# A change to a kernel

A Trainium2 kernel in Tile. Each change is traced through the code before it is run; then its result is given, and at the end why.

## The inputs

From the reference program:

~~~python
D_MODEL = 1024
BATCH = 1
SEQ = 256
DEPTH = 1
DEC_BATCH = 8
DEC_SEQ = 4
PAST_LEN = 2048
PAGE_SIZE = 128
N_META = 16
D_FF = 2816
CONV_A_WIDTH = 3
D_CONV_A = D_MODEL
SSM_EXPAND = 2
D_SSM = SSM_EXPAND * D_MODEL
SSM_HEAD_DIM = 64
SSM_HEADS = D_SSM // SSM_HEAD_DIM
SSM_GROUPS = 4
HEADS_PER_GROUP = SSM_HEADS // SSM_GROUPS
SSM_STATE = 128
SSM_CONV_WIDTH = 4
SSM_CHUNK = 128
D_XBC = D_SSM + 2 * SSM_GROUPS * SSM_STATE
PROJ_SPLITS = (D_CONV_A, D_CONV_A, D_CONV_A, D_SSM, D_XBC, SSM_HEADS, D_MODEL, D_MODEL)
D_IN_PROJ = 3 * D_CONV_A + D_SSM + D_XBC + SSM_HEADS + 2 * D_MODEL
EPS = 1e-6
kernel_name = "hybrid_shortconv_ssd_macaron_step"
_first_inputs = setup_inputs
_narrow_inputs = setup_inputs
~~~

The reference program's inputs, by name, type and shape:

~~~text
x_prompt: float32 [1, 256, 1024]
x_sample: float32 [8, 4, 1024]
state_conv_a: float32 [1, 8, 2, 1024]
state_ssm_conv: float32 [1, 8, 3, 3072]
state_ssm: float32 [1, 8, 32, 64, 128]
meta_tokens: float32 [16, 1024]
norm_ffn1: float32 [1, 1024]
ffn1_w_gu: float32 [1, 1024, 5632]
ffn1_w_down: float32 [1, 2816, 1024]
norm_mix: float32 [1, 1024]
w_in: float32 [1, 1024, 10272]
conv_a_w: float32 [1, 3, 1024]
w_a_out: float32 [1, 1024, 1024]
ssm_conv_w: float32 [1, 4, 3072]
ssm_conv_b: float32 [1, 3072]
dt_bias: float32 [1, 32]
a_log: float32 [1, 32]
d_skip: float32 [1, 32]
ssm_norm_w: float32 [1, 2048]
w_b_out: float32 [1, 2048, 1024]
w_o: float32 [1, 1024, 1024]
norm_ffn2: float32 [1, 1024]
ffn2_w_gu: float32 [1, 1024, 5632]
ffn2_w_down: float32 [1, 2816, 1024]
norm_final: float32 [1024]
~~~

## The kernel

This version passes the check below. Parts that the changes do not touch are left out, as marked.

~~~python
from contextlib import ExitStack
import numpy as np
import concourse.bass as bass
import concourse.tile as tile
from concourse import mybir
from concourse._compat import with_exitstack
F32 = mybir.dt.float32
F32R = mybir.dt.float32r
AF = mybir.ActivationFunctionType
ALU = mybir.AluOpType
P = 128
D = 1024
DC = D // P
FF = 2816
FC = FF // P
NM = 16
NP = 256
NB = 8
NT = 4
S0 = NM + NP
T = S0 + NB * NT
TM = T - NM
NL = 16
TL = S0 - NL
H = 32
HD = 64
G = 4
XC = 16
XBC = XC + 2 * G
# ... lines 30 to 32 left out
AHEAD = {"1": 2, "2": 1}
# ... lines 34 to 41 left out
V_AW = V_CB + XBC
V_DS = V_AW + 3 * DC
# ... lines 44 to 46 left out
NV = V_AL + H
C_ID, C_TRI, C_GT, C_ONE, C_GTM, C_ONEM, C_GTS, C_TRIS, C_BM, C_MC, C_EPS, C_EPSG, C_MEAN, C_MEANG = (
    0, 128, 256, 384, 512, 640, 768, 896, 928, 936, 937, 938, 940, 1068)
NCONST = 1196
# ... lines 51 to 53 left out
        before = [(ph, m, k) for ph, m in group for k in range(nk - 1)]
# ... lines 55 to 98 left out
def tile_step(ctx: ExitStack, tc: tile.TileContext, wst: bass.AP, xT: bass.AP, vec: bass.AP,
# ... lines 100 to 102 left out
    te, act, dve, pool = nc.tensor, nc.scalar, nc.vector, nc.gpsimd
    wp = ctx.enter_context(tc.tile_pool(name="wp", bufs=3, reuse_waits="tile"))
    pp = ctx.enter_context(tc.tile_pool(name="pp", bufs=1, reuse_waits="tile"))
    psm = ctx.enter_context(tc.tile_pool(name="psm", bufs=4, space=bass.MemoryType.PSUM, reuse_waits="tile"))
    pss = ctx.enter_context(tc.tile_pool(name="pss", bufs=4, space=bass.MemoryType.PSUM, reuse_waits="tile"))
    dram = ctx.enter_context(tc.tile_pool(name="dram", bufs=1, space=bass.MemoryType.DRAM))
    def opened(side, name):
        st = ExitStack()
        return st, st.enter_context(tc.tile_pool(name=name, bufs=1, side=side, reuse_waits="tile"))
    h_st, hp = opened("right", "hp1")
    h = hp.tile([P, DC, T], F32, name="h")
    V = pp.tile([P, NV], F32, name="V")
    VN = pp.tile([P, V_CW], F32, name="VN")
    K = pp.tile([P, NCONST], F32, name="K")
# ... lines 117 to 121 left out
    ident = K[:, C_ID:C_ID + P]
# ... lines 123 to 162 left out
    def run_due(force=False):
        while True:
            ready = [d for d in due if force or d[0] <= clock["t"]]
# ... lines 166 to 182 left out
    operands = {}
# ... lines 184 to 187 left out
    def drive(ph_stop=None, m_stop=None):
        i = clock["i"]
        while i < len(PROGRAM):
# ... lines 191 to 193 left out
            if e[0] == "mm":
                _, ph, m, k, first, last = e
# ... lines 196 to 200 left out
                c0, c1 = spans[ph]
                if first:
                    pl, tag = (pss, "s") if ph in ("g1", "u1") and m == AHEAD["1"] else (psm, "m")
# ... lines 204 to 207 left out
                xh, xl = operands[ph](m, k)
# ... lines 209 to 217 left out
            else:
                _, ph, m = e
                c0, c1 = spans[ph]
# ... lines 221 to 226 left out
        ps = pss.tile([P, 512], F32, name=name + "_ss", tag="s")[:, :r.shape[-1]]
        for j, q in enumerate(sqs):
            te.matmul(ps, lhsT=K[:, mean:mean + P], rhs=q, start=j == 0, stop=j == len(sqs) - 1)
        act.activation(t, ps, AF.Abs_reciprocal_sqrt, scale=-1.0, bias=K[:, eps:eps + 1])
# ... lines 231 to 233 left out
    def scaled_splits(name, pl, tag, chunks, x, r, hi, lo, w):
        prev = []
        def low():
# ... lines 237 to 240 left out
        def one(k):
# ... lines 242 to 250 left out
        act.activation(hi, x, AF.Copy, scale=w)
        dve.scalar_tensor_tensor(out=lo, in0=x, scalar=w, in1=hi.bitcast(F32),
                                 op0=ALU.mult, op1=ALU.subtract)
    class Norm:
        def __init__(self, name, v0, c0, pl, split=True):
            self.name, self.v, self.c0, self.n, self.pl = name, v0, c0, T - c0, pl
            self.split = split
            self.r = rr[:, :self.n]
            self.acc = pl.tile([P, self.n], F32, name=name + "_acc", tag="nacc")
            if split:
                self.raw = [pl.tile([P, DC, self.n], F32R, name=name + q, tag="nraw" + q) for q in "hl"]
# ... lines 262 to 290 left out
    def ffn(i, norm, fp, hook, parts=None):
        c0, n = norm.c0, norm.n
# ... lines 293 to 340 left out
        te.matmul(wps, lhsT=warm[:, 0:P], rhs=warm, start=True, stop=True)
# ... lines 342 to 345 left out
        ps = [c for c in cuts(u) if c[0] // (KT * P) == k % 2]
# ... lines 347 to 365 left out
    mix_st, mp = opened("left", "mix")
    nmx.finish()
    nmx.scaled()
    xs = mp.tile([P, XBC, T], F32, name="xs")
# ... lines 370 to 373 left out
    def ytile(name, dt):
        return mp.tile([P, XC, TM], dt, name=name, tag="ytile")
# ... lines 376 to 388 left out
    def ev_x(m, ps):
# ... lines 390 to 392 left out
        act.activation(sb[:, :, 3:7], blocks(ps, S0, NT), AF.Copy)
        pool.tensor_copy(sb[:, :, 0:3], hs_t[:, m])
        c = xp.tile([P, CW], F32, name=f"cv{m}", tag="cv", bufs=4)
        pair.append((m, b, c))
        if len(pair) < 2:
            return
        for m, b, c in pair:
            act.activation(c[:, :CN], b[:, 0:CN], AF.Copy, scale=vcol(V_CW + 4 * m))
        for q in range(1, 4):
            for m, b, c in pair:
                dve.scalar_tensor_tensor(out=c[:, :CN], in0=b[:, q:q + CN], scalar=vcol(V_CW + 4 * m + q),
                                         in1=c[:, :CN], op0=ALU.mult, op1=ALU.add)
        for m, b, c in pair:
            pool.tensor_copy(ocs[:, m], tails(b, S0, 7, 3))
        both = list(pair)
        pair.clear()
        cb.append(cb.pop(0))
        cb.append(cb.pop(0))
        def last():
            for m, b, c in both:
                bias = vcol(V_CB + m)
                act.activation(xs[:, m, 0:S0], c[:, 0:S0], AF.Silu, bias=bias)
                act.activation(blocks(xs[:, m, :], S0, NT), blocks(c, 3 + S0, 7)[:, :, 0:NT], AF.Silu, bias=bias)
            ssd.bc = ssd.bc or both[1][0] == 1
        after(1, last)
    acs = {}
    def ev_ac(m, ps):
        t = mp.tile([P, TM + 2], F32, name=f"act{m}", tag="act", bufs=2)
        act.activation(t, ps, AF.Copy)
        acs[m] = t
    def ev_ah(m, ps):
        b = ab[m % 2]
        t = acs.pop(m)
# ... lines 426 to 428 left out
        dve.tensor_tensor(out=sb[:, :, 2:6], in0=blocks(ps, 2 + NP, NT), in1=blocks(t, 2 + NP, NT), op=ALU.mult)
        pool.tensor_copy(oca[:, m], tails(b, NP, 6, 2))
        c = mp.tile([P, AW], F32, name=f"cva{m}", tag="cv", bufs=2)
        w = [vcol(V_AW + 3 * m + q) for q in range(3)]
        act.activation(c[:, :AN], b[:, 0:AN], AF.Copy, scale=w[0])
        for q in range(1, 3):
            dve.scalar_tensor_tensor(out=c[:, :AN], in0=b[:, q:q + AN], scalar=w[q], in1=c[:, :AN],
                                     op0=ALU.mult, op1=ALU.add)
        acs[m] = c
    def ev_ab(m, ps):
        c = acs.pop(m)
        t = mp.tile([P, TM], F32, name=f"yat{m}", tag="act", bufs=2)
        dve.tensor_tensor(out=t[:, 0:NP], in0=ps[:, 0:NP], in1=c[:, 0:NP], op=ALU.mult)
        dve.tensor_tensor(out=blocks(t, NP, NT), in0=blocks(ps, NP, NT),
                          in1=blocks(c, 2 + NP, 6)[:, :, 0:NT], op=ALU.mult)
        act.activation(ya[0][:, m, :], t, AF.Copy)
        dve.tensor_tensor(out=ya[1][:, m, :], in0=t, in1=ya[0][:, m, :].bitcast(F32), op=ALU.subtract)
    gt = {}
    def ev_ga(m, ps):
        if m < nraw:
            t = mp.tile([P, TM], F32, name=f"gar{m}", tag="act", bufs=2)
            dve.tensor_tensor(out=t, in0=ps, in1=nmx.r[:, NM:], op=ALU.mult)
            ps = t
        act.activation(yas[:, m, :], ps, AF.Tanh, scale=0.5)
    def ev_gb(m, ps):
        gt[m] = yp.tile([P, TM], F32, name=f"gb{m}", tag="gb", bufs=DC)
        act.activation(gt[m], ps, AF.Tanh, scale=0.5)
    def ev_ya(m, ps):
        dve.scalar_tensor_tensor(out=yas[:, m, :], in0=yas[:, m, :], scalar=1.0, in1=ps,
                                 op0=ALU.add, op1=ALU.mult)
# ... lines 459 to 461 left out
    spans.update({"x": (0, T), "dt": (0, T), "ac": (NM - 2, T), "ah": (NM - 2, T), "ab": (NM, T),
                  "ga": (NM, T), "ya": (NM, T), "z": (NM, T), "gb": (NM, T), "yb": (NM, T), "wo": (NM, T)})
# ... lines 464 to 466 left out
        operands[ph] = op
    operands["ya"] = lambda m, k: (ya[0][:, k, :], ya[1][:, k, :])
    drive("dt")
    run_due(True)
    hd = dram.tile([P, DC, T], F32, name="hd")
    nc.sync.dma_start(hd, h)
    raw_st.close()
    h_st.close()
    x_st, xp = opened("left", "xphase")
    cb = [xp.tile([P, 3 + S0 + NB * 7 + 4], F32, name=f"cb{i}") for i in range(4)]
    hs_t = xp.tile([P, XBC, NB, 3], F32, name="hist")
    ocs = xp.tile([P, XBC, NB + 1, 3], F32, name="ocs")
# ... lines 479 to 485 stand in the diff
    run_due(True)
    flush_side()
    nc.sync.dma_start(o_cs, ocs)
    x_st.close()
    ssd_st, ssd.sp = opened("right", "ssd")
    ssd.exps()
    done = {("z", g): 0 for g in range(G)}
    done.update({("y", g): 0 for g in range(G)})
    szt = []
    rg = {}
    def ready(what, g):
        done[what, g] += 1
        if done["z", g] < 4 or done["y", g] < 3:
            return
        acc = mp.tile([P, TM], F32, name=f"gacc{g}", tag="gacc")
        for m in range(4 * g, 4 * g + 4):
            y = xs[:, m, NM:]
            dve.tensor_tensor(out=y, in0=y, in1=szt[0][:, m, :], op=ALU.mult)
            q = acc if m % 4 == 0 else mp.tile([P, TM], F32, name=f"ysq{m}", tag="cv", bufs=2)
            act.activation(q, y, AF.Square)
            if m % 4:
                pool.tensor_tensor(out=acc, in0=acc, in1=q, op=ALU.add)
        rg[g] = szt[0][:, 4 * g, :]
        after(DEFER, lambda: rms(f"g{g}", [acc], C_MEANG, C_EPSG, rg[g], szt[0][:, 4 * g + 1, :]))
    def ev_z(m, ps):
        if not szt:
            szt.append(ytile("sz", F32))
        t = mp.tile([P, TM], F32, name=f"zt{m}", tag="act", bufs=2)
        act.activation(t, ps, AF.Tanh, scale=0.5)
        dve.scalar_tensor_tensor(out=szt[0][:, m, :], in0=t, scalar=1.0, in1=ps, op0=ALU.add, op1=ALU.mult)
        ready("z", m // 4)
    handlers["z"] = ev_z
    ssd.ready = lambda g: ready("y", g)
    side += [ssd.prompt(), ssd.sample()]
# ... lines 520 to 526 left out
    h = hp.tile([P, DC, T], F32, name="h2")
    nc.sync.dma_start(h, hd)
    yn_st, yp = opened("right", "yn")
    yn = [yp.tile([P, XC, TM], F32R, name="yn" + q) for q in "hl"]
    mgt = ytile("merged", F32R)
    mg = [mgt[:, 0:DC], mgt[:, DC:XC]]
    for g in range(G):
        scaled_splits(f"g{g}", yp, "sz", range(4 * g, 4 * g + 4), lambda k: xs[:, k, NM:], rg[g],
                      lambda k: yn[0][:, k, :], lambda k: yn[1][:, k, :], lambda k: vcol(V_SN + k))
    def ev_yb(m, ps):
        t = yp.tile([P, TM], F32, name=f"mg{m}", tag="sz", bufs=3)
        dve.scalar_tensor_tensor(out=t, in0=gt.pop(m), scalar=1.0, in1=ps, op0=ALU.add, op1=ALU.mult)
        dve.tensor_tensor(out=t, in0=t, in1=yas[:, m, :], op=ALU.add)
# ... lines 540 to 547 left out
    n2 = Norm("n2", V_N2, NM, rawp)
    def ev_wo(m, ps):
        dve.tensor_tensor(out=h[:, m, NM:], in0=ps, in1=h[:, m, NM:], op=ALU.add)
# ... lines 551 to 556 left out
    nf = Norm("nf", V_NF, NM, fp, split=False)
    hn = fp.tile([P, DC, TM], F32, name="hn")
    def last_chunk(m, a, b):
        nf.chunk(m, a, b)
        if b == TM:
            act.activation(hn[:, m, :], h[:, m, NM:], AF.Copy, scale=vcol(V_NF + m))
    halves = ((0, TM // 2), (TM // 2, TM))
    ffn("2", n2, fp, last_chunk, halves)
    drive()
    run_due(True)
    for a, b in halves:
        nf.finish(a, b)
    for i, (m0, m1) in enumerate(((0, 1), (1, 2), (2, 4), (4, 6), (6, DC))):
        o = hn[:, m0:m1, :]
        dve.tensor_tensor(out=o, in0=o, in1=nf.r.unsqueeze(1).to_broadcast([P, m1 - m0, TM]), op=ALU.mult)
        (nc.scalar if i % 2 else nc.sync).dma_start(o_y[:, m0:m1], o)
    f_st.close()
# ... lines 574 to 581 stand in the diff
        self.bc = False
        self.xl, self.yd = {}, {}
    def ps(self, tag="s", bufs=None):
        self.n += 1
        return self.pss.tile([P, 512], F32, name=f"sps{self.n}", tag=tag, bufs=bufs)
    def t(self, name, shape, bufs=1, dt=F32, tag=None):
        self.n += 1
        return self.sp.tile(shape, dt, name=f"{name}_{self.n}", tag=tag or name, bufs=bufs)
    def setup(self, psd, xp):
        nc, K, V = self.nc, self.K, self.V
        te, act, dve, pool = nc.tensor, nc.scalar, nc.vector, nc.gpsimd
        ident = K[:, C_ID:C_ID + P]
# ... lines 594 to 605 stand in the diff
        p = self.ps()
        for i in range(4):
            src = raw[:, i * P:(i + 1) * P] if i < 2 else reps[:, i - 2]
            te.transpose(p[:, i * P:(i + 1) * P], src, ident)
        yield
        x, s, q = (xp.tile([P, 4, H], F32, name="dt" + i) for i in "xsq")
        ee = xp.tile([P, 5, H], F32, name="dte")
        e, an = ee[:, 0:4], ee[:, 4]
        self.dt = dt = self.t("dtt", [P, 4, H])
        self.da = da = self.t("dta", [P, 4, H])
        def bc(t):
            return t.unsqueeze(1).to_broadcast([P, 4, H])
        dve.tensor_tensor(out=x, in0=p.rearrange("p (i c) -> p i c", i=4)[:, :, 0:H],
                          in1=bc(V[:, V_DTB:V_DTB + H]), op=ALU.add)
        dve.scalar_tensor_tensor(out=e, in0=x, scalar=-1.0, in1=x, op0=ALU.mult, op1=ALU.min)
        dve.tensor_copy(an, V[:, V_AL:V_AL + H])
        act.activation(ee, ee, AF.Exp)
        dve.tensor_scalar(out=s, in0=e, scalar1=2.0, scalar2=None, op0=ALU.add)
        dve.reciprocal(q, s)
        dve.tensor_tensor(out=s, in0=e, in1=q, op=ALU.mult)
        dve.tensor_tensor(out=e, in0=s, in1=s, op=ALU.mult)
        dve.tensor_scalar(out=q, in0=e, scalar1=1.0 / 15, scalar2=None, op0=ALU.mult)
        for c in (13, 11, 9, 7, 5, 3):
            dve.scalar_tensor_tensor(out=q, in0=q, scalar=1.0 / c, in1=e, op0=ALU.add, op1=ALU.mult)
        dve.scalar_tensor_tensor(out=q, in0=q, scalar=1.0, in1=s, op0=ALU.add, op1=ALU.mult)
        dve.tensor_scalar(out=q, in0=q, scalar1=2.0, scalar2=None, op0=ALU.mult)
        dve.scalar_tensor_tensor(out=dt, in0=x, scalar=0.0, in1=q, op0=ALU.max, op1=ALU.add)
        dve.scalar_tensor_tensor(out=da, in0=dt, scalar=-1.0, in1=bc(an), op0=ALU.mult, op1=ALU.mult)
# ... lines 634 to 665 stand in the diff
        act.activation(ct, q[:, NM:T + NL], AF.Copy)
        self.cd = self.dram.tile([H, NP], F32, name="cumd")
        self.cds = self.dram.tile([H, NX], F32, name="cumds")
        nc.sync.dma_start(self.cd, ct[:, 0:NP])
        nc.sync.dma_start(self.cds, ct[:, NP:])
        self.ms = self.t("ms", [NX, H, NX])
        nc.sync.dma_start(self.ms, self.cds.partition_broadcast(NX))
        cl = xp.tile([32, NB], F32, name="cuml")
        act.activation(cl, q[:, S0:T].rearrange("p (b t) -> p b t", t=NT)[:, :, NT - 1], AF.Copy)
        self.cdl = self.dram.tile([H, NB], F32, name="cumdl")
        nc.sync.dma_start(self.cdl, cl)
        self.dec = self.t("dec", [P, H, NB])
        nc.sync.dma_start(self.dec, self.cdl.partition_broadcast(P))
        self.ec = self.t("ec", [P, XC, NS])
        for half in range(2):
# ... lines 681 to 688 stand in the diff
        act.activation(mks[0:NS, 0:NS], K[0:NS, C_TRIS:C_TRIS + NS], AF.Copy)
        act.activation(mks[NS:NX, NS:NX], K[NS:NX, C_TRI + NS:C_TRI + NX], AF.Copy)
        yield
        while not self.bc:
            yield
        xs = self.xs
        bc = xp.tile([P, 2 * G, NX], F32, name="bcs")
        act.activation(bc[:, :, 0:NS], xs[:, XC:XBC, S0:T], AF.Copy)
        act.activation(bc[:, :, NS:NX], xs[:, XC:XBC, TL:S0], AF.Copy)
        yield
        p = self.ps()
        for g in range(G):
            te.matmul(p[0:NX, g * NX:(g + 1) * NX], lhsT=bc[:, g], rhs=bc[:, G + g], start=True, stop=True)
        self.cbs = self.t("cbs", [NX, G, NX], tag="gacc")
# ... lines 703 to 720 stand in the diff
        dve.tensor_scalar(out=self.ms, in0=self.ms, scalar1=0.0, scalar2=None, op0=ALU.min)
        yield
    def exps(self):
        act, dve = self.nc.scalar, self.nc.vector
        K, NX = self.K, NB * NT + NL
        er, ms = self.er, self.ms
        act.activation(er, er, AF.Exp)
        act.activation(ms, ms, AF.Exp)
        act.activation(self.ec, self.ec, AF.Exp)
        act.activation(self.dec, self.dec, AF.Exp)
# ... lines 731 to 752 stand in the diff
        ident = K[:, C_ID:C_ID + P]
        NH = 8
        tok = ((NM, P), (P, S0))
        col = ((0, P - NM), (P - NM, NP))
        NE = S0 - P
        box = {}
        def load(hg):
            if hg < NH:
                box["acb"] = self.t("acb", [P, 4, NP])
                nc.sync.dma_start(box["acb"], self.cd[4 * hg:4 * hg + 4, :].partition_broadcast(P))
        def group(g):
            p = self.ps()
            for c in range(2):
                te.matmul(p[:, slice(*col[c])], lhsT=xs[:, XC + g, c * P:(c + 1) * P],
                          rhs=xs[:, XC + G + g, slice(*tok[c])], start=True, stop=True)
            cbm = box["cbm"] = self.t("cbm", [P, NP])
            dve.tensor_tensor(out=cbm, in0=p[:, 0:NP], in1=self.mk, op=ALU.mult)
            yield
            p = self.ps()
            for c in range(2):
                te.transpose(p[:, c * P:(c + 1) * P], xs[:, XC + g, c * P:(c + 1) * P], ident)
            bt = box["bt"] = self.t("bt", [P, 2, P])
            act.activation(bt, p[:, 0:2 * P].rearrange("p (i n) -> p i n", i=2), AF.Copy)
            yield
        def tokens(hg):
            hs = slice(4 * hg, 4 * hg + 4)
            xd = box["xd", hg] = self.t("xd", [P, 2, 4, HD], bufs=2)
            xr = box["xr", hg] = self.t("xr", [P, 2, 4, HD])
            p = self.ps()
            for c in range(2):
                for j in range(2):
                    te.transpose(p[:, (2 * c + j) * P:(2 * c + j + 1) * P], xs[:, 2 * hg + j, c * P:(c + 1) * P],
                                 ident)
            pv = p.rearrange("p (c h d) -> p c h d", c=2, h=4)
            for o, f in ((xd, self.dt), (xr, self.dtr)):
                dve.tensor_tensor(out=o, in0=pv, op=ALU.mult,
                                  in1=f[:, 0:2, hs].unsqueeze(3).to_broadcast([P, 2, 4, HD]))
            yield
        def weights(hg):
            acb = box["acb"]
            w = box["w", hg] = self.t("w", [P, 4, NP])
            for j in range(4):
                for c in range(2):
                    t = slice(*col[c])
                    act.activation(w[:, j, t], acb[:, j, t], AF.Relu, scale=-1.0,
                                   bias=self.cum[:, c, 4 * hg + j:4 * hg + j + 1])
                if j % 2:
                    act.activation(w[:, j - 1:j + 1], w[:, j - 1:j + 1], AF.Exp, scale=-1.0)
                    yield
            eb = box["eb", hg] = self.t("eb", [P, 2, NE])
            for half in range(2):
                a = slice(64 * half, 64 * half + 64)
                act.activation(eb[a], acb[a].rearrange("p (j k) t -> p j k t", k=2)[:, :, half, slice(*col[1])], AF.Exp)
            dve.tensor_tensor(out=w, in0=w, in1=box["cbm"].unsqueeze(1).to_broadcast([P, 4, NP]), op=ALU.mult)
            load(hg + 1)
            yield
        def states(hg):
            hs = slice(4 * hg, 4 * hg + 4)
            g, q = divmod(hg, 2)
            while g not in self.xl:
                yield
            xr, bt = box.pop(("xr", hg)), box["bt"]
            h1, hf = self.t("h1", [P, 4, HD]), self.t("hf", [P, 4, HD], bufs=2, tag="tmp")
            box["h", hg] = h1
            p = self.ps()
# ... lines 818 to 824 stand in the diff
            dve.tensor_tensor(out=hf, in0=h1, op=ALU.mult,
                              in1=self.etot[:, hs].unsqueeze(2).to_broadcast([P, 4, HD]))
            dve.tensor_tensor(out=hf, in0=b.rearrange("p (h d) -> p h d", h=4), in1=hf, op=ALU.add)
            nc.sync.dma_start(self.o_hp[hg], hf.rearrange("p h d -> p (h d)"))
            yield
        def outputs(hg):
            g, q = divmod(hg, 2)
            while g not in self.yd:
                yield
            xd, w, eb, h1 = (box.pop((q, hg)) for q in ("xd", "w", "eb", "h"))
            py = self.ps()
            po = self.ps()
            for j in range(2):
                te.matmul(po[:, j * NE:(j + 1) * NE], lhsT=h1[:, 2 * j:2 * j + 2].rearrange("p h d -> p (h d)"),
                          rhs=xs[:, XC + G + g, P:S0], start=True, stop=True)
            for j in range(2):
                for c in range(2):
                    a, b = col[c]
                    for k in range(2):
                        te.matmul(py[64 * k:64 * k + 64, j * NP + a:j * NP + b],
                                  lhsT=xd[:, c, 2 * j + k], rhs=w[:, 2 * j + k, a:b], start=True, stop=True)
            t1 = self.t("t1", [P, 2, NE], bufs=2, tag="tmp")
            dve.tensor_tensor(out=t1, in0=po[:, 0:2 * NE].rearrange("p (j t) -> p j t", j=2), in1=eb, op=ALU.mult)
            yl = self.yd[g][:, 2 * q:2 * q + 2, NB * NT:]
            dve.tensor_tensor(out=t1[:, :, P:], in0=t1[:, :, P:], in1=yl, op=ALU.add)
            for j in range(2):
                y = xs[:, 2 * hg + j, NM:S0]
                m = V_DS + 2 * hg + j
                dve.scalar_tensor_tensor(out=y, in0=y, scalar=V[:, m:m + 1], in1=py[:, j * NP:(j + 1) * NP],
                                         op0=ALU.mult, op1=ALU.add)
            y = xs[:, 2 * hg:2 * hg + 2, P:S0]
            dve.tensor_tensor(out=y, in0=y, in1=t1, op=ALU.add)
            self.ready(g)
            yield
        load(0)
        yield from group(0)
        yield from tokens(0)
        yield from weights(0)
        for hg in range(NH):
            yield from states(hg)
            if hg + 1 < NH:
                yield from tokens(hg + 1)
                if hg % 2:
                    yield from group((hg + 1) // 2)
            yield from outputs(hg)
            if hg + 1 < NH:
                yield from weights(hg + 1)
    def sample(self):
        nc, K, V, xs = self.nc, self.K, self.V, self.xs
        te, act, dve, pool = nc.tensor, nc.scalar, nc.vector, nc.gpsimd
        ident = K[:, C_ID:C_ID + P]
        NS = NB * NT
        NX = NS + NL
        hts = {}
        def load(u):
            if u < 2 * G:
                hts[u] = self.t("h0", [P, 4, 512], bufs=3)
                nc.sync.dma_start(hts[u], self.h0[u // 2, u % 2])
# ... lines 883 to 917 stand in the diff
                c, k = divmod(j, 2)
                te.matmul(pd[64 * k:64 * k + 64, c * NX:(c + 1) * NX], lhsT=xt[g][:, j],
                          rhs=self.ms[:, 8 * g + j], start=True, stop=True)
            yd = self.t("yd", [P, 4, NX], bufs=2)
            act.activation(yd, pd[:, 0:4 * NX].rearrange("p (c t) -> p c t", c=4), AF.Copy)
            self.yd[g] = yd
        def store():
            while late:
                u = late.pop()
                nc.sync.dma_start(self.o_hs[u // 2, u % 2], hts.pop(u))
# ... lines 928 to 954 stand in the diff
            store()
# ... lines 956 to 990 stand in the diff
    import concourse.bacc as bacc
    from concourse.bass_utils import run_bass_kernel_spmd
    a = {k: np.asarray(v) for k, v in inputs.items()}
    f = np.float32
    def chan(v, width=1):
        v = v.reshape(width, -1, P)
        return v.transpose(2, 1, 0).reshape(P, -1)
    w_in = a["w_in"][0]
    o = np.cumsum([0, D, D, D, 2048, 3072, H, D, D])
    mats = {"g1": a["ffn1_w_gu"][0][:, :FF], "u1": a["ffn1_w_gu"][0][:, FF:], "d1": a["ffn1_w_down"][0],
            "g2": a["ffn2_w_gu"][0][:, :FF], "u2": a["ffn2_w_gu"][0][:, FF:], "d2": a["ffn2_w_down"][0],
# ... lines 1002 to 1006 left out
    for t, (_, ph, m, k, _, _) in enumerate(TILES):
        wst[t // UT, :, t % UT] = mats[ph][k * P:(k + 1) * P, m * P:(m + 1) * P]
    x = np.concatenate([a["meta_tokens"], a["x_prompt"][0], a["x_sample"].reshape(NB * NT, D)], 0)
    xT = np.ascontiguousarray(x.reshape(T, DC, P).transpose(2, 1, 0))
    vec = np.concatenate([
        chan(a["norm_ffn1"][0]), chan(a["norm_mix"][0]), chan(a["norm_ffn2"][0]), chan(a["norm_final"]),
        chan(a["ssm_conv_w"][0], 4), chan(a["ssm_conv_b"][0]), chan(a["conv_a_w"][0], 3),
        chan(np.repeat(a["d_skip"][0], HD)), chan(a["ssm_norm_w"][0]),
# ... lines 1015 to 1018 left out
    con[:, C_TRI:C_TRI + P] = i[:, None] <= i[None, :]
    con[:, C_GT:C_GT + P] = i[:, None] > i[None, :]
    con[:, C_ONE:C_ONE + P] = 1
    con[:, C_GTM:C_GTM + P] = (i[:, None] > i[None, :]) & (i[:, None] < NM)
    con[:, C_ONEM:C_ONEM + P] = i[:, None] < NM
    j = i % 32
    same = i[:32, None] // NT == j[None, :] // NT
    con[:32, C_GTS:C_GTS + P] = (i[:32, None] > j[None, :]) & same
    con[:32, C_TRIS:C_TRIS + 32] = (i[:32, None] <= i[None, :32]) & same[:, :32]
    con[:, C_BM:C_BM + NB] = j[:, None] // NT == np.arange(NB)[None, :]
    con[:, C_MC] = i < NM
    con[:, C_MEAN:C_MEAN + P], con[:, C_EPS] = -4 / D, 4 * EPS
    con[:, C_MEANG:C_MEANG + P], con[:, C_EPSG] = -4 / (HD * H // G), 16 * EPS
    hist = a["state_ssm_conv"][0].reshape(NB, 3, XBC, P).transpose(3, 2, 0, 1)
    hista = a["state_conv_a"][0].reshape(NB, 2, DC, P).transpose(3, 2, 0, 1)
    h0 = a["state_ssm"][0].reshape(2, 4, G, 512, P).transpose(2, 0, 4, 1, 3)
    arrays = {"wst": wst.reshape(NU, P, UT * P), "xT": xT, "vec": vec, "con": con, "hist": hist, "hista": hista,
              "h0": h0}
    arrays = {k: np.ascontiguousarray(v, dtype=f) for k, v in arrays.items()}
    outs = {"o_y": (P, DC, TM), "o_ca": (P, DC, NB + 1, 2), "o_cs": (P, XBC, NB + 1, 3),
            "o_hp": (8, P, 256), "o_hs": (G, 2, P, 4, 512)}
    nc = bacc.Bacc("TRN2", target_bir_lowering=False, num_devices=1)
    aps = [nc.dram_tensor(k, v.shape, F32, kind="ExternalInput").ap() for k, v in arrays.items()]
# ... lines 1042 to 1046 left out
    ca = r["o_ca"].transpose(2, 3, 1, 0).reshape(NB + 1, 2, D)
    cs = r["o_cs"].transpose(2, 3, 1, 0).reshape(NB + 1, 3, XBC * P)
    hp = r["o_hp"].reshape(8, P, 4, HD).transpose(0, 2, 3, 1).reshape(H, HD, P)
    hs = r["o_hs"].reshape(G, 2, P, 4, 8, HD).transpose(1, 3, 0, 4, 5, 2).reshape(NB, H, HD, P)
    c = np.ascontiguousarray
    return (c(y[None, :NP]), c(y[NP:].reshape(NB, NT, D)), c(ca[None, :1]), c(cs[None, :1]), c(hp[None, None]),
            c(ca[None, 1:]), c(cs[None, 1:]), c(hs[None]))
~~~

## The check

Each version is built for the chip and then run in the instruction-level simulator with its race detector on. The run must end, and the outputs must be finite and agree with the reference within bounds. A version can fail by a data race, a semaphore race, a deadlock, NaN or inf, wrong values, a read of memory that it has not written, or a refusal by the build. The simulator fills memory that was never written with NaN and refuses most reads of bytes that still belong to an earlier tile. Tile gives a tile its slot at its first write; tiles of one tag take their slots in the order in which the code first writes them, while other ready work may be reordered; a deadlock over slots is found when the kernel is built.

## Change 1, to the kernel above

~~~diff
--- before.py
+++ after.py
@@ -479,7 +479,7 @@
     nc.sync.dma_start(hs_t, hist)
     for t in cb:
         pool.memset(t[:, 0:3], 0.0)
-    ssd = Scan(tc, mp, pss, dram, xs, V, K, h0, o_hp, o_hs)
+    ssd = Scan(tc, mp, pss, psm, dram, xs, V, K, h0, o_hp, o_hs)
     dt_box["fn"] = lambda ps: side.append(ssd.setup(ps, xp))
     wanted["rate"] = RATE1
     drive("ac")
@@ -574,8 +574,8 @@
     raw_st.close()
     h_st.close()
 class Scan:
-    def __init__(self, tc, mp, pss, dram, xs, V, K, h0, o_hp, o_hs):
-        self.nc, self.sp, self.pss, self.dram = tc.nc, mp, pss, dram
+    def __init__(self, tc, mp, pss, psm, dram, xs, V, K, h0, o_hp, o_hs):
+        self.nc, self.sp, self.pss, self.psm, self.dram = tc.nc, mp, pss, psm, dram
         self.xs, self.V, self.K = xs, V, K
         self.h0, self.o_hp, self.o_hs = h0, o_hp, o_hs
         self.n = 0
@@ -594,12 +594,14 @@
         raw = xp.tile([P, T], F32, name="dtraw")
         reps = xp.tile([P, 2, P], F32, name="dtrep")
         act.activation(raw, psd, AF.Copy)
-        act.activation(reps[:, 0].rearrange("p (k t) -> p k t", t=NL),
-                       raw[:, TL:S0].unsqueeze(1).to_broadcast([P, P // NL, NL]), AF.Copy)
-        act.activation(reps[:, 1].rearrange("p (k t) -> p k t", t=NB * NT),
-                       raw[:, S0:T].unsqueeze(1).to_broadcast([P, 4, NB * NT]), AF.Copy)
-        gtl = xp.tile([NL, P // NL, NL], F32, name="gtl")
-        act.activation(gtl, K[0:NL, C_GT:C_GT + NL].unsqueeze(1).to_broadcast([NL, P // NL, NL]), AF.Copy)
+        self.mixed(reps[:, 0:1], raw.unsqueeze(1))
+        self.rows(xp, reps[:, 1:2], raw[:, S0:T].unsqueeze(1))
+        NX = NB * NT + NL
+        gtl = xp.tile([NX, P // NL, NL], F32, name="gtl")
+        dl = slice(NB * NT, NX)
+        act.activation(gtl[dl], K[dl, C_GT + NX - NL:C_GT + NX].unsqueeze(1).to_broadcast([NL, P // NL, NL]), AF.Copy)
+        gtr = xp.tile([NB * NT, 1, P], F32, name="gtr")
+        self.rows(xp, gtr, K[0:NB * NT, C_GTS:C_GTS + NB * NT].unsqueeze(1))
         yield
         yield
         yield
@@ -634,32 +636,33 @@
         yield
         p = self.ps()
         pv = p[:, 0:5 * H].rearrange("p (i c) -> p i c", c=H)
-        dl = da[0:NL, 2]
+        one, tri = K[dl, C_ONE:C_ONE + P], K[dl, C_TRI + NX - NL:C_TRI + NX + NL]
+        dl = da[dl, 2]
+        ds = da[0:NB * NT, 2]
         te.matmul(pv[:, 0], lhsT=K[:, C_GT:C_GT + P], rhs=da[:, 0], start=True, stop=True)
         te.matmul(pv[:, 1], lhsT=K[:, C_GT:C_GT + P], rhs=da[:, 1], start=True, stop=False)
-        te.matmul(pv[:, 1], lhsT=K[0:NL, C_ONE:C_ONE + P], rhs=dl, start=False, stop=True)
-        te.matmul(pv[:, 2], lhsT=gtl.rearrange("p k t -> p (k t)"), rhs=dl, start=True, stop=True)
-        te.matmul(pv[:, 3], lhsT=K[0:32, C_GTS:C_GTS + P], rhs=da[0:32, 3], start=True, stop=True)
+        te.matmul(pv[:, 1], lhsT=one, rhs=dl, start=False, stop=True)
+        te.matmul(pv[:, 2], lhsT=gtl[NX - NL:NX].rearrange("p k t -> p (k t)"), rhs=dl, start=True, stop=True)
+        te.matmul(pv[:, 3], lhsT=gtr[:, 0], rhs=ds, start=True, stop=True)
         te.matmul(pv[:, 4], lhsT=K[:, C_ONE:C_ONE + P], rhs=da[:, 1], start=True, stop=False)
-        te.matmul(pv[:, 4], lhsT=K[0:NL, C_ONE:C_ONE + P], rhs=dl, start=False, stop=True)
+        te.matmul(pv[:, 4], lhsT=one, rhs=dl, start=False, stop=True)
         self.er = self.t("er", [P, 5, H])
         dve.tensor_copy(self.er, pv)
         yield
         NS = NB * NT
-        NX = NS + NL
         p = self.ps()
-        tri = K[:, C_TRI:C_TRI + P]
+        tri0 = K[:, C_TRI:C_TRI + P]
         self.cum = self.t("cum", [P, 3, H])
-        te.matmul(p[:, 0:2 * H].rearrange("p (i c) -> p i c", c=H), lhsT=tri, rhs=da[:, 0:2], start=True, stop=True)
-        te.matmul(p[0:32, 2 * H:3 * H], lhsT=K[0:32, C_TRIS:C_TRIS + 32], rhs=da[0:32, 3], start=True, stop=True)
-        te.matmul(p[32:64, 2 * H:3 * H], lhsT=K[0:NL, C_TRI:C_TRI + 32], rhs=dl, start=True, stop=True)
+        te.matmul(p[:, 0:2 * H].rearrange("p (i c) -> p i c", c=H), lhsT=tri0, rhs=da[:, 0:2], start=True, stop=True)
+        te.matmul(p[0:32, 2 * H:3 * H], lhsT=K[0:32, C_TRIS:C_TRIS + 32], rhs=ds, start=True, stop=True)
+        te.matmul(p[32:64, 2 * H:3 * H], lhsT=tri, rhs=dl, start=True, stop=True)
         q = p[0:32, P:]
         for i in range(2):
-            te.matmul(q[:, P * i:P * (i + 1)], lhsT=da[:, i], rhs=tri, start=True, stop=True)
+            te.matmul(q[:, P * i:P * (i + 1)], lhsT=da[:, i], rhs=tri0, start=True, stop=True)
         te.matmul(q[:, TL:S0], lhsT=da[:, 1], rhs=K[:, C_ONE:C_ONE + NL], start=True, stop=False)
-        te.matmul(q[:, TL:S0], lhsT=dl, rhs=K[0:NL, C_TRI:C_TRI + NL], start=False, stop=True)
-        te.matmul(q[:, S0:T], lhsT=da[0:32, 3], rhs=K[0:32, C_TRIS:C_TRIS + 32], start=True, stop=True)
-        te.matmul(q[:, T:T + NL], lhsT=dl, rhs=K[0:NL, C_TRI:C_TRI + NL], start=True, stop=True)
+        te.matmul(q[:, TL:S0], lhsT=dl, rhs=tri[:, 0:NL], start=False, stop=True)
+        te.matmul(q[:, S0:T], lhsT=ds, rhs=K[0:32, C_TRIS:C_TRIS + 32], start=True, stop=True)
+        te.matmul(q[:, T:T + NL], lhsT=dl, rhs=tri[:, 0:NL], start=True, stop=True)
         dve.tensor_copy(self.cum[:, 0:2], p[:, 0:2 * H].rearrange("p (i c) -> p i c", c=H))
         dve.tensor_copy(self.cum[0:NX, 2], p[0:NX, 2 * H:3 * H])
         ct = xp.tile([32, NP + NX], F32, name="cumt")
@@ -681,8 +684,8 @@
             nc.sync.dma_start(self.ec[64 * half:64 * half + 64],
                               self.cds[:, 0:NS].rearrange("(c k) t -> k c t", k=2)[half].partition_broadcast(64))
         self.mk = self.t("mk", [P, NP])
-        act.activation(self.mk[:, 0:P - NM], tri[:, NM:P], AF.Copy)
-        act.activation(self.mk[:, P - NM:2 * P - NM], tri, AF.Copy)
+        act.activation(self.mk[:, 0:P - NM], tri0[:, NM:P], AF.Copy)
+        act.activation(self.mk[:, P - NM:2 * P - NM], tri0, AF.Copy)
         act.activation(self.mk[:, 2 * P - NM:], K[:, C_ONE:C_ONE + NL], AF.Copy)
         mks = xp.tile([NX, NX], F32, name="mks")
         pool.memset(mks, 0.0)
@@ -703,18 +706,28 @@
         dve.tensor_tensor(out=self.cbs, in0=p[0:NX, 0:G * NX].rearrange("p (g t) -> p g t", g=G),
                           in1=mks.unsqueeze(1).to_broadcast([NX, G, NX]), op=ALU.mult)
         yield
-        for what in ("bs", "bl"):
-            rep = self.four(xp, XC, what == "bl")
+        kd = self.kd = self.t("kd", [P, 6])
+        for i, bs in enumerate(((4, 5, 6, 7), (2, 3, 6, 7), (0, 2, 4, 6), (1, 3, 5, 7))):
+            dve.tensor_tensor(out=kd[:, i:i + 1], in0=K[:, C_BM + bs[0]:C_BM + bs[0] + 1],
+                              in1=K[:, C_BM + bs[1]:C_BM + bs[1] + 1], op=ALU.add)
+            for b in bs[2:]:
+                dve.tensor_tensor(out=kd[:, i:i + 1], in0=kd[:, i:i + 1], in1=K[:, C_BM + b:C_BM + b + 1], op=ALU.add)
+        dve.tensor_scalar(out=kd[:, 4:6], in0=kd[:, 0:2], scalar1=2.0, scalar2=-1.0, op0=ALU.mult, op1=ALU.add)
+        dve.tensor_tensor(out=kd[:, 5:6], in0=kd[:, 4:5], in1=kd[:, 5:6], op=ALU.mult)
+        for what, src in (("bs", self.sample_rows), ("bl", self.mixed_rows)):
+            r = src(xp, XC)
             yield
             p = self.ps()
             for g in range(G):
-                te.transpose(p[:, g * P:(g + 1) * P], rep[:, g], ident)
-            bs = self.t(what, [P, G, P], dt=F32R)
-            setattr(self, what, bs)
-            pv = p.rearrange("p (g n) -> p g n", g=G)
-            act.activation(bs, pv, AF.Copy)
-            for a in (32, 96):
-                dve.tensor_tensor(out=bs[a:a + 32], in0=pv[a:a + 32], in1=bs[a:a + 32].bitcast(F32), op=ALU.subtract)
+                te.transpose(p[:, g * P:(g + 1) * P], r[:, g], ident)
+            o = self.t(what, [P, G, P], dt=F32R)
+            setattr(self, what, o)
+            a = slice(0 if what == "bs" else 64, P)
+            low = kd[a, 1:2] if what == "bs" else kd[a, 0:1]
+            pv = p.rearrange("p (g n) -> p g n", g=G)[a]
+            act.activation(o[a], pv, AF.Copy)
+            dve.scalar_tensor_tensor(out=o[a], in0=pv, scalar=low, in1=o[a].bitcast(F32), op0=ALU.mult,
+                                     op1=ALU.subtract)
             yield
         dve.tensor_tensor(out=self.ms, in0=self.ms, op=ALU.subtract,
                           in1=self.cum[0:NX, 2].unsqueeze(2).to_broadcast([NX, H, NX]))
@@ -731,22 +744,39 @@
         self.etot = er[:, 4]
         self.dtr = self.t("dtr", [P, 4, H])
         dve.tensor_tensor(out=self.dtr, in0=self.dt, in1=er[:, 0:4], op=ALU.mult)
-        even = self.t("even", [P, 1])
-        act.activation(even, K[:, C_BM:C_BM + 1], AF.Copy)
-        for b in range(1, NL // NT):
-            dve.tensor_tensor(out=even, in0=even, in1=K[:, C_BM + b:C_BM + b + 1], op=ALU.add)
-        dve.tensor_scalar(out=self.dtr[:, 2], in0=self.dtr[:, 2], scalar1=even, scalar2=None, op0=ALU.mult)
+        for i in (2, 3):
+            dve.tensor_scalar(out=self.dtr[:, i], in0=self.dtr[:, i], scalar1=self.kd[:, i + 2:i + 3], scalar2=None,
+                              op0=ALU.mult)
         for g in range(G):
             a = ms[:, 8 * g:8 * g + 8]
             dve.tensor_tensor(out=a, in0=a, in1=self.cbs[:, g].unsqueeze(1).to_broadcast([NX, 8, NX]), op=ALU.mult)
-    def four(self, pl, c0, tail=False):
-        a, n = (TL, NL) if tail else (S0, NB * NT)
+    def mixed(self, out, x):
+        act, n = self.nc.scalar, out.shape[1]
+        k = P // NL - 2
+        act.activation(out[:, :, 0:NB * NT], x[:, :, S0:T], AF.Copy)
+        for j in range(n):
+            act.activation(out[:, j, NB * NT:].rearrange("p (k t) -> p k t", t=NL),
+                           x[:, j, TL:S0].unsqueeze(1).to_broadcast([P, k, NL]), AF.Copy)
+    def rows(self, pl, out, x):
+        act, (p, n, _) = self.nc.scalar, out.shape
         self.n += 1
-        r = pl.tile([P, 4, P // n, n], F32, name=f"four{self.n}", tag="tmp", bufs=2)
-        src = self.xs[:, c0:c0 + 4, a:a + n].unsqueeze(2).to_broadcast([P, 4, P // n, n])
-        for j in range(4):
-            self.nc.scalar.activation(r[:, j], src[:, j], AF.Copy)
-        return r.rearrange("p j k t -> p j (k t)")
+        t = pl.tile([p, n, 4, 2, NT], F32, name=f"rows{self.n}", tag="rows", bufs=1)
+        for q in range(2):
+            act.activation(t[:, :, :, q], x[:, :, 16 * q:16 * q + 16].rearrange("p n (i t) -> p n i t", t=NT), AF.Copy)
+        for j in range(n):
+            act.activation(out[:, j].rearrange("p (i c w) -> p i c w", c=4, w=2 * NT),
+                           t[:, j].rearrange("p i q t -> p i (q t)").unsqueeze(2).to_broadcast([p, 4, 4, 2 * NT]),
+                           AF.Copy)
+    def sample_rows(self, pl, c0):
+        self.n += 1
+        r = pl.tile([P, 4, P], F32, name=f"srows{self.n}", tag="tmp", bufs=2)
+        self.rows(pl, r, self.xs[:, c0:c0 + 4, S0:T])
+        return r
+    def mixed_rows(self, pl, c0):
+        self.n += 1
+        r = pl.tile([P, 4, P], F32, name=f"mrows{self.n}", tag="tmp", bufs=2)
+        self.mixed(r, self.xs[:, c0:c0 + 4, :])
+        return r
     def prompt(self):
         nc, K, V, xs = self.nc, self.K, self.V, self.xs
         te, act, dve, pool = nc.tensor, nc.scalar, nc.vector, nc.gpsimd
@@ -818,7 +848,7 @@
             a, b = p[:, 0:2 * P], p[:, 2 * P:]
             te.matmul(a, lhsT=bt[:, 0], rhs=xr[:, 0].rearrange("p h d -> p (h d)"), start=True, stop=True)
             te.matmul(b, lhsT=bt[:, 1], rhs=xr[:, 1].rearrange("p h d -> p (h d)"), start=True, stop=False)
-            te.matmul(b, lhsT=self.bl[:, g], rhs=self.xl[g][:, 2 * P * q:2 * P * (q + 1)], start=False, stop=True)
+            te.matmul(b, lhsT=self.bl[64:P, g], rhs=self.xl[g][64:P, 2 * P * q:2 * P * (q + 1)], start=False, stop=True)
             if q:
                 del self.xl[g]
             act.activation(h1, a.rearrange("p (h d) -> p h d", h=4), AF.Copy)
@@ -883,35 +913,38 @@
         xst, rep, xt = {}, {}, {}
         yo = self.t("yo", [P, XC, NS])
         late = []
-        def splits(name, pv, dtr, bufs):
-            xr = self.t("xrs", [P, 8, HD], bufs=2, tag="tmp")
-            dve.tensor_tensor(out=xr, in0=pv, op=ALU.mult, in1=dtr.unsqueeze(2).to_broadcast([P, 8, HD]))
-            xf = xr.rearrange("p h d -> p (h d)")
-            o = self.t(name, [P, 512], bufs=bufs, dt=F32R)
-            act.activation(o, xf, AF.Copy)
-            dve.tensor_tensor(out=o[64:P], in0=xf[64:P], in1=o[64:P].bitcast(F32), op=ALU.subtract)
-            return o
         def tokens(g):
             hs = slice(8 * g, 8 * g + 8)
-            xt[g] = self.t("xdts", [NX, 8, HD])
-            for o, i in ((xst, 3), (self.xl, 2)):
-                if i == 2:
-                    rep[g] = self.four(self.sp, 4 * g, True)
-                    yield
+            def turned(src):
                 p = self.ps()
-                src = rep.pop(g)
                 for j in range(4):
                     te.transpose(p[:, j * P:(j + 1) * P], src[:, j], ident)
-                del src
-                pv = p.rearrange("p (h d) -> p h d", h=8)
-                a = slice(0, NS) if i == 3 else slice(NS, NX)
-                dve.tensor_tensor(out=xt[g][a], in0=pv[a], op=ALU.mult,
-                                  in1=self.dt[a, i, hs].unsqueeze(2).to_broadcast([a.stop - a.start, 8, HD]))
-                if i == 2:
-                    while self.xl:
-                        yield
-                o[g] = splits("xst" if i == 3 else "xl", pv, self.dtr[:, i, hs], i - 1)
+                return p.rearrange("p (h d) -> p h d", h=8)
+            def decayed(pv, i, a):
+                xr = self.t("xrs", [P, 8, HD], bufs=2, tag="tmp")
+                dve.tensor_tensor(out=xr[a], in0=pv[a], op=ALU.mult,
+                                  in1=self.dtr[a, i, hs].unsqueeze(2).to_broadcast([a.stop - a.start, 8, HD]))
+                return xr.rearrange("p h d -> p (h d)")
+            xf = decayed(turned(rep.pop(g)), 3, slice(0, P))
+            o = xst[g] = self.t("xst", [P, 512], bufs=2, dt=F32R)
+            act.activation(o, xf, AF.Copy)
+            dve.scalar_tensor_tensor(out=o, in0=xf, scalar=self.kd[:, 0:1], in1=o.bitcast(F32), op0=ALU.mult,
+                                     op1=ALU.subtract)
+            del xf
+            m = self.mixed_rows(self.sp, 4 * g)
+            yield
+            pv = turned(m)
+            del m
+            xt[g] = self.t("xdts", [NX, 8, HD])
+            dve.tensor_tensor(out=xt[g], in0=pv[0:NX], op=ALU.mult,
+                              in1=self.dt[0:NX, 2, hs].unsqueeze(2).to_broadcast([NX, 8, HD]))
+            while self.xl:
                 yield
+            xf = decayed(pv, 2, slice(64, P))
+            o = self.xl[g] = self.t("xl", [P, 512], dt=F32R)
+            act.activation(o[64:P], xf[64:P], AF.Copy)
+            dve.tensor_tensor(out=o[96:P], in0=xf[96:P], in1=o[96:P].bitcast(F32), op=ALU.subtract)
+            yield
         def diagonal(g):
             pd = self.ps()
             for j in range(8):
@@ -928,27 +961,26 @@
                 load(u + 3)
         for u in range(3):
             load(u)
-        rep[0] = self.four(self.sp, 0)
+        cc = self.t("cc", [P, 2 * (P + NT)])
+        pool.memset(cc, 0.0)
+        rep[0] = self.sample_rows(self.sp, 0)
         yield
         yield from tokens(0)
         diagonal(0)
         yield
-        for u in range(2 * G):
-            g, q = divmod(u, 2)
+        for g in range(G):
             gs = slice(4 * g, 4 * g + 4)
-            ht = hts[u]
-            if q == 0:
-                cc = self.t("cc", [P, 2 * NS], bufs=2)
-                act.activation(cc.rearrange("p (k t) -> p k t", k=2),
-                               xs[:, XC + G + g, S0:T].unsqueeze(1).to_broadcast([P, 2, NS]), AF.Copy)
-            bm = self.t("bm", [P, 4, P], dt=F32R)
-            for j in range(4):
-                b = C_BM + 4 * q + j
-                act.activation(bm[:, j], self.bs[:, g].bitcast(F32), AF.Copy, scale=K[:, b:b + 1])
+            act.activation(cc.rearrange("p (q w) -> p q w", q=2)[:, :, 0:P].rearrange("p q (j r) -> p q j r", j=4)
+                           [:, :, :, 0:NT],
+                           xs[:, XC + G + g, S0:T].rearrange("p (q j t) -> p q j t", q=2, j=4), AF.Copy)
+            bm = self.t("bm", [P, 2, P], dt=F32R)
+            for q in range(2):
+                act.activation(bm[:, q], self.bs[:, g].bitcast(F32), AF.Copy, scale=self.kd[:, 2 + q:3 + q])
             p = self.ps()
-            for j in range(4):
-                a = 4 * NT * q + NT * j
-                te.matmul(p[32 * j:32 * j + 32], lhsT=cc[:, a:a + NS], rhs=ht[:, j], start=True, stop=True)
+            for q in range(2):
+                for j in range(4):
+                    te.matmul(p[32 * j:32 * j + 32], lhsT=cc[:, P * q + 32 * j:P * q + 32 * j + 32],
+                              rhs=hts[2 * g + q][:, j], start=q == 0, stop=q == 1)
             yr = self.t("yr", [P, 4, P], tag="tmp", bufs=2)
             act.activation(yr, p.rearrange("p (c n) -> p c n", c=4), AF.Copy)
             yield
@@ -956,35 +988,46 @@
             p = self.ps()
             for c in range(4):
                 te.transpose(p[:, c * P:(c + 1) * P], yr[:, c], ident)
-            y, ec = (t[:, gs, 4 * NT * q:4 * NT * (q + 1)].rearrange("p c (b t) -> p c b t", b=4)
-                     for t in (yo, self.ec))
-            dve.tensor_tensor(out=y, in0=p.rearrange("p (c b n) -> p c b n", c=4, b=4)[:, :, :, 0:NT], in1=ec,
-                              op=ALU.mult)
-            yield
-            if q == 0 and g + 1 < G:
-                rep[g + 1] = self.four(self.sp, 4 * g + 4)
-            for j in range(4):
-                o = ht[:, j]
-                oh = o.rearrange("p (h d) -> p h d", h=8)
-                dec = self.dec[:, 8 * g:8 * g + 8, 4 * q + j].unsqueeze(2).to_broadcast([P, 8, HD])
-                dve.tensor_tensor(out=oh, in0=oh, in1=dec, op=ALU.mult)
-                p = self.ps()
-                te.matmul(p, lhsT=bm[:, j], rhs=xst[g], start=True, stop=True)
-                dve.tensor_tensor(out=o, in0=p, in1=o, op=ALU.add)
+            del yr
+            for q in range(2):
+                y, ec = (t[:, gs, 4 * NT * q:4 * NT * (q + 1)].rearrange("p c (b t) -> p c b t", b=4)
+                         for t in (yo, self.ec))
+                dve.tensor_tensor(out=y, in0=p.rearrange("p (c b n) -> p c b n", c=4, b=4)[:, :, :, NT * q:NT * q + NT],
+                                  in1=ec, op=ALU.mult)
+            if g + 1 < G:
+                rep[g + 1] = self.sample_rows(self.sp, 4 * g + 4)
+            yield
+            for q in range(2):
+                ht = hts[2 * g + q]
+                for j in range(4):
+                    oh = ht[:, j].rearrange("p (h d) -> p h d", h=8)
+                    dec = self.dec[:, 8 * g:8 * g + 8, 4 * q + j].unsqueeze(2).to_broadcast([P, 8, HD])
+                    dve.tensor_tensor(out=oh, in0=oh, in1=dec, op=ALU.mult)
+                    if j % 2:
+                        yield
+                store()
+                ps = [(self.psm if j == 3 else self.pss).tile([P, 512], F32, name=f"up{g}_{q}_{j}",
+                                                             tag="m" if j == 3 else "s") for j in range(4)]
+                for j in range(4):
+                    a = slice(32 * j, 32 * j + 32)
+                    te.matmul(ps[j], lhsT=bm[a, q], rhs=xst[g][a], start=True, stop=True)
+                for j in range(4):
+                    dve.tensor_tensor(out=ht[:, j], in0=ps[j], in1=ht[:, j], op=ALU.add)
+                del ps
                 yield
-                if q == 1 and j == 1 and g + 1 < G:
-                    yield from tokens(g + 1)
-                if q == 1 and j == 3 and g + 1 < G:
-                    diagonal(g + 1)
-                    yield
-            late.append(u)
-            if q == 1:
-                y = xs[:, gs, S0:T]
-                ds = V[:, V_DS + 4 * g:V_DS + 4 * g + 4].unsqueeze(2).to_broadcast([P, 4, NS])
-                dve.tensor_tensor(out=yo[:, gs], in0=yo[:, gs], in1=self.yd[g][:, :, 0:NS], op=ALU.add)
-                dve.tensor_tensor(out=y, in0=y, in1=ds, op=ALU.mult)
-                dve.tensor_tensor(out=y, in0=y, in1=yo[:, gs], op=ALU.add)
-                self.ready(g)
+                yield
+                late.append(2 * g + q)
+                if q == 0:
+                    y = xs[:, gs, S0:T]
+                    ds = V[:, V_DS + 4 * g:V_DS + 4 * g + 4].unsqueeze(2).to_broadcast([P, 4, NS])
+                    dve.tensor_tensor(out=yo[:, gs], in0=yo[:, gs], in1=self.yd[g][:, :, 0:NS], op=ALU.add)
+                    dve.tensor_tensor(out=y, in0=y, in1=ds, op=ALU.mult)
+                    dve.tensor_tensor(out=y, in0=y, in1=yo[:, gs], op=ALU.add)
+                    self.ready(g)
+            if g + 1 < G:
+                yield from tokens(g + 1)
+                diagonal(g + 1)
+                yield
         store()
         yield
 def kernel(**inputs):
~~~

### Trace

1. Hunks in order.
- `Scan` gains `psm` (PSUM, tag "m", 4 slots).
- `setup` head: `reps[:,0]` is samples then tail copies, `reps[:,1]` is "rows" order; `gtl` moves to partitions 32:48; new `gtr`.
- Cumulative-sum matmuls: `dl` = `da[32:48,2]`, `ds` = `da[0:32,2]`; two banks of tag "s".
- `mk`: rename to `tri0`.
- `kd` [128,6]; `bs`, `bl` rebuilt, `bl` on 64:128 only.
- `exps`: `dtr[:,2:4]` times `kd[:,4:6]`; new helpers, tags "rows", "tmp".
- `states`: last matmul on rows 64:128.
- `tokens`: rewritten; tags "tmp", "xst", "xl".
- `sample`: one trip per group; `cc` [128,264] zeroed once; four PSUM tiles per update; "h0" has 3 slots.

2. Layouts. `mixed`: columns 0:32 hold sample tokens, 32:128 hold k = 8−2 = 6 tail copies. After the transpose `da[0:32,2]` is samples and `da[32:48,2]` the tail. `rows` gives position 32i+8c+4q+t for batch 4q+i, 4·4·8 = 128 columns. `tri` = `K[32:48, C_TRI+32:C_TRI+64]` and the `gtl` source are the triangles shifted by 32 on both axes, so they hold the old values. `dl` is used as a slice in `one, tri = K[dl, ...]` before it is rebound. Shapes agree.

3. First bank, `pv`. Each matmul starts both operands on the same partition (0 or 32), a legal tile position. In TensorE order:
- `pv[:,0]`, `pv[:,1]` start: 128 rows.
- `pv[:,1]` with `lhsT=one, rhs=dl`: rows 32:48.
- `te.matmul(pv[:, 2], lhsT=gtl[NX - NL:NX]..., rhs=dl`: rows 32:48, output partitions 0:128, columns 64:96.
- `te.matmul(pv[:, 3], lhsT=gtr[:, 0], rhs=ds`: rows 0:32, output partitions 0:128, columns 96:128.

The last two are neighbours, each fits a 32-row tile, at row positions 32 and 0, and both write one bank on all four quadrants. Does anything separate them? Before the change both sat at row 0 (`da[0:NL, 2]`, `da[0:32, 3]`), so the pairing is new. The Trainium skill, PSUM — Partial Sum Buffer, states that different row tiles may not access one bank at the same time, that software must synchronise them, and that two such writes of one tiling mode into one bank and quadrant raised the collision error at four or more fp32 columns; these have 32. The Trainium skill, TensorE: Matmul & The Clock Gate, states that matmuls start and finish in program order, yet those in distinct row groups run concurrently, a few nanoseconds apart. Tile gives two TensorE instructions queue order only. The columns are disjoint and no line puts a wait between them. This is an unordered pair of writes to one bank.

4. Second bank. `p[0:32, 64:96]` (row 0) and `p[32:64, 64:96]` (row 32) land in different quadrants, the milder case. Then `q = p[0:32, P:]`: `q[:, TL:S0]` with `lhsT=dl` (row 32), `q[:, S0:T]` with `lhsT=ds` (row 0), `q[:, T:T + NL]` with `lhsT=dl` (row 32), back to back, all in quadrant 0. Two more pairs of the step 3 kind. The written-bits are sound in both banks: each open group ends before the next `start=True`.

5. Masks and signs. With b = (p%32)//4 = 2c+q: `kd0` is c∈{2,3}, `kd1` is c∈{1,3}, `kd2` is q=0, `kd3` is q=1; `kd4` = −,−,+,+ over c and `kd5` = +,−,−,+. `pv*low − hi` gives −hi at low=0 and lo at low=1.
- `bs` over c: −hi, lo, −hi, lo. `xst`: −hi, −hi, lo, lo of x·`kd5`. Raw product signs +,−,−,+ are cancelled by `kd5`, leaving all four cross terms positive.
- `bl` in blocks of 16 from 64: −hi, lo, −hi, lo. `xl`: hi on 64:96, lo on 96:128, with `kd4` = −,+,−,+ over those blocks. Positive again.

`er[:,2]` repeats every 16 partitions and `er[:,3]` follows `gtr`, matching both layouts. The arithmetic holds.

6. Unwritten bytes. `bl`, `xl` and the second `xrs` are written on 64:128; `lhsT=self.bl[64:P, g], rhs=self.xl[g][64:P, ...]` reads exactly those. `kd[:,0:4]` is written in the loop before 4:6 is derived. `gtl` is read on 32:48 only. That `states` matmul is a 64-row tile accumulating onto the bytes of a 128-row one, another tiling mode; the Trainium skill does not say whether that collides.

7. `cc`. Width 264, w = 132; data sits at 132q+32j+t. For q=0, j=3 the window 96:128 has data at offsets 0:4; for q=1, j=0 the window 128:160 has data at 132:136, offsets 4:8; q=1, j=3 ends at 256 ≤ 264. The rest is zero from `pool.memset(cc, 0.0)`. Four `start` matmuls each clear the bits of their own quadrant 32j, so the q=1 matmuls add. All use 128 rows. The reads `[..., NT * q:NT * q + NT]` pick the right columns.

8. "h0" slots. Loads 0,1,2 come first. g=0 reads 0,1; q=0 queues 0; the `store()` at q=1 stores 0 and loads 3. g=1 reads 2,3; its first `store()` frees 1 and loads 4; q=1 stores 2 and loads 5. g=3 reads 6,7, with 7 loaded when 4 was stored in g=2; the final `store()` sends 7. Never more than three are live.

9. Update matmuls. `lhsT=bm[a, q], rhs=xst[g][a]` uses row tiles 0, 32, 64, 96, each into its own tile `ps[j]`, hence its own bank; the rule broken in step 3 is kept here. Three "s" slots are taken with no yield before their DVE reads, and `prompt` holds none over a yield. How many "m" slots `drive` keeps open at that moment is in lines left out.

10. "tmp" in the scan pool, 2 slots. Across any yield `sample` holds one tile: `rep`, `m` or `yr`. `rep[g+1]` is written after the transposes that read `yr`; `m` follows `xf` once `rep` is consumed. `hf` and `t1` are consumed within their step, which leaves a slot that always frees. `pv` held over `while self.xl` plus `py` and `po` makes 3 of 4 banks.

11. Weighing. Values, initialisation and printed slot counts close. The open fault is the row-32 and row-0 matmul pair into one bank in `setup`, present on every schedule because nothing makes TensorE wait between the two, and met early, before the scan. A slot deadlock on "m" is only possible and rests on unseen lines. The forecast is a PSUM bank conflict at `pv[:, 2]` and `pv[:, 3]`, with the `q` matmuls next; a pass would need the detector to accept queue order across row tiles.

Verdict before the run: it fails with a data race (chance of passing: 27 in 100).

### Result

The version failed with a data race.

~~~text
PsumBankConflict: PSUM bank conflict (core 0): PE WRITE(sps6_2964) and the earlier PE WRITE(sps6_2964) both use PSUM bank 5, partitions 0-31, and nothing orders them: the earlier instruction is PE instruction #1931 and engine PE is only synchronized with PE instructions through #1896. PSUM collision: two Tensor Engine matmuls from different row tiles (stationary operands at SBUF partitions 32 and 0, tiling mode 32x128) write the same PSUM bank quadrant (partitions 0-127 and 0-127) without ordering. The PE array runs different row tiles of one tiling mode concurrently; on trn2 this is NRT error 1004 (PSUM_COLLISION) at 4 or more fp32 columns per matmul and silently wrong sums at 1-2 columns.
Prior Instruction I-2968 :  PE Matmult out=[dt.float32@sps6_2964_set+64:[[512, 128], [1, 32]]] in=[dt.float32@dta_5_2894_set+4160:[[128, 16], [1, 32]], dt.float32@gtl_2742_set+4096:[[128, 16], [1, 128]]] start_tensor_calc=True stop_tensor_calc=True tile_size=(32, 128) tile_position=(32, 0) 
Current Instruction I-2969 :  PE Matmult out=[dt.float32@sps6_2964_set+96:[[512, 128], [1, 32]]] in=[dt.float32@dta_5_2894_set+64:[[128, 32], [1, 32]], dt.float32@gtr_2744_set:[[128, 32], [1, 128]]] start_tensor_calc=True stop_tensor_calc=True tile_size=(32, 128) tile_position=(0, 0) 
~~~

## Trying a fix

Step 3 found this: the earlier write, I-2968, at offset 64 and tile_position (32, 0), is `pv[:, 2]`; the current one, I-2969, at offset 96 and (0, 0), is `pv[:, 3]`. Step 4's pairs in `q` repeat it. The `ds` results need a bank of their own.

~~~diff
--- before.py
+++ after.py
@@ -644,9 +644,14 @@
         te.matmul(pv[:, 1], lhsT=one, rhs=dl, start=False, stop=True)
         te.matmul(pv[:, 2], lhsT=gtl[NX - NL:NX].rearrange("p k t -> p (k t)"), rhs=dl, start=True, stop=True)
-        te.matmul(pv[:, 3], lhsT=gtr[:, 0], rhs=ds, start=True, stop=True)
+        sr = self.ps()
+        te.matmul(sr[:, 0:H], lhsT=gtr[:, 0], rhs=ds, start=True, stop=True)
+        te.matmul(sr[0:32, H:2 * H], lhsT=K[0:32, C_TRIS:C_TRIS + 32], rhs=ds, start=True, stop=True)
+        te.matmul(sr[0:32, 2 * H:2 * H + NB * NT], lhsT=ds, rhs=K[0:32, C_TRIS:C_TRIS + 32], start=True, stop=True)
         te.matmul(pv[:, 4], lhsT=K[:, C_ONE:C_ONE + P], rhs=da[:, 1], start=True, stop=False)
         te.matmul(pv[:, 4], lhsT=one, rhs=dl, start=False, stop=True)
         self.er = self.t("er", [P, 5, H])
-        dve.tensor_copy(self.er, pv)
+        dve.tensor_copy(self.er[:, 0:3], pv[:, 0:3])
+        dve.tensor_copy(self.er[:, 3], sr[:, 0:H])
+        dve.tensor_copy(self.er[:, 4], pv[:, 4])
         yield
         NS = NB * NT
@@ -655,5 +660,4 @@
         self.cum = self.t("cum", [P, 3, H])
         te.matmul(p[:, 0:2 * H].rearrange("p (i c) -> p i c", c=H), lhsT=tri0, rhs=da[:, 0:2], start=True, stop=True)
-        te.matmul(p[0:32, 2 * H:3 * H], lhsT=K[0:32, C_TRIS:C_TRIS + 32], rhs=ds, start=True, stop=True)
         te.matmul(p[32:64, 2 * H:3 * H], lhsT=tri, rhs=dl, start=True, stop=True)
         q = p[0:32, P:]
@@ -662,10 +666,12 @@
         te.matmul(q[:, TL:S0], lhsT=da[:, 1], rhs=K[:, C_ONE:C_ONE + NL], start=True, stop=False)
         te.matmul(q[:, TL:S0], lhsT=dl, rhs=tri[:, 0:NL], start=False, stop=True)
-        te.matmul(q[:, S0:T], lhsT=ds, rhs=K[0:32, C_TRIS:C_TRIS + 32], start=True, stop=True)
         te.matmul(q[:, T:T + NL], lhsT=dl, rhs=tri[:, 0:NL], start=True, stop=True)
         dve.tensor_copy(self.cum[:, 0:2], p[:, 0:2 * H].rearrange("p (i c) -> p i c", c=H))
-        dve.tensor_copy(self.cum[0:NX, 2], p[0:NX, 2 * H:3 * H])
+        dve.tensor_copy(self.cum[0:NS, 2], sr[0:NS, H:2 * H])
+        dve.tensor_copy(self.cum[NS:NX, 2], p[NS:NX, 2 * H:3 * H])
         ct = xp.tile([32, NP + NX], F32, name="cumt")
-        act.activation(ct, q[:, NM:T + NL], AF.Copy)
+        act.activation(ct[:, 0:NP], q[:, NM:S0], AF.Copy)
+        act.activation(ct[:, NP:NP + NS], sr[0:32, 2 * H:2 * H + NS], AF.Copy)
+        act.activation(ct[:, NP + NS:], q[:, T:T + NL], AF.Copy)
         self.cd = self.dram.tile([H, NP], F32, name="cumd")
         self.cds = self.dram.tile([H, NX], F32, name="cumds")
@@ -675,5 +681,6 @@
         nc.sync.dma_start(self.ms, self.cds.partition_broadcast(NX))
         cl = xp.tile([32, NB], F32, name="cuml")
-        act.activation(cl, q[:, S0:T].rearrange("p (b t) -> p b t", t=NT)[:, :, NT - 1], AF.Copy)
+        act.activation(cl, sr[0:32, 2 * H:2 * H + NS].rearrange("p (b t) -> p b t", t=NT)[:, :, NT - 1], AF.Copy)
+        del sr
         self.cdl = self.dram.tile([H, NB], F32, name="cumdl")
         nc.sync.dma_start(self.cdl, cl)
~~~

All three `ds` matmuls now write `sr`, so neither old bank mixes rows 0 and 32; the row-32 matmul into `pv[:, 1]` after a 128-row one was not the pair reported. Every reader of the moved columns is split. `sr` takes one more of the four "s" slots across one yield and is dropped after `cl`. A hidden later fault in the rewritten scan is the main risk; the deadlock risk is small. Chance of passing: 77 in 100.

The patched version passed the check.

The run confirms that the fault is cured, though the patched version was not run on a chip. Short matmuls at rows 0 and 32 now write separate banks without an added wait; the layout stays, at the price of one more "s" slot and extra copies. The moves out of the second bank were not tested alone. "Every reader of the moved columns is split" is false: the `cl` copy is only redirected. "Neither old bank mixes rows 0 and 32" holds for the short matmuls alone: both banks still take 128-row matmuls, which start at row 0, beside the row-32 ones, and the check accepts that.

## Why change 1 failed

The rule is the one that step 3 took from the page PSUM — Partial Sum Buffer: different row tiles of one tiling mode may not write one bank quadrant unsynchronised, even on disjoint columns. The earlier kernel was protected because `da[0:NL, 2]` and `da[0:32, 3]` both start at partition 0.

On a chip the same fault is to be expected: the page records error 1004 from 4 columns up; this kernel on a chip is not run.

The trace in hindsight. The forecast of failure was right, by the real cause, and step 3 decided it. Step 4's pairs in `q` were not reported, since the run stopped first. Its "Two more pairs" is short: `p[0:32, 2 * H:3 * H]` at row 0 also shares quadrant 0 with the row-32 writes of `q`. Step 3's list stops before the row-32 matmul into `pv[:, 4]`, which shares the bank with `pv[:, 3]` too. The patched version separates these as well. Step 9 rested on left-out lines for the "m" slots; both versions built, so no slot deadlock exists. The 64-row accumulate that step 6 left in doubt stands unchanged in the patched version, so the pass closes it for the simulator alone.

To carry over. When a change moves a matmul's operands to another start partition and the contraction is short enough for a row tile, list the matmuls into the same PSUM tile with their start partitions. Two different row positions of one tile size writing one bank quadrant need separate PSUM tiles, a wait or an explicit drain between them, or a common start partition.
